# A change to a kernel

A Trainium2 kernel in Tile. Each change is traced through the code before it is run; then its result is given, and at the end why.

## The inputs

From the reference program:

~~~python
D_MODEL = 1024
BATCH = 1
SEQ = 512
DEPTH = 2
CHUNK = 64
Q_BLOCK = 128
PLE_DIM = 256
RMS_EPS = 1e-6
SB_HEADS = 8
SB_HEAD_DIM = 64
SB_WIDTH = SB_HEADS * SB_HEAD_DIM
DA_HEADS = 4
DA_HEAD_DIM = 64
DA_V_DIM = 2 * DA_HEAD_DIM
DA_QK_WIDTH = DA_HEADS * 2 * DA_HEAD_DIM
DA_WIDTH = DA_HEADS * DA_V_DIM
ROPE_THETA = 500000.0
ROPE_DIM = DA_HEAD_DIM // 4
N_GROUPS = 4
EXPERTS_PER_GROUP = 8
N_EXPERTS = N_GROUPS * EXPERTS_PER_GROUP
TOP_K = 2
EXPERT_HIDDEN = 256
MOE_BLOCK = 256
IN_SIZES = (SB_WIDTH, SB_WIDTH, SB_WIDTH, DA_QK_WIDTH, DA_QK_WIDTH, DA_WIDTH, D_MODEL, D_MODEL)
IN_WIDTH = sum(IN_SIZES)
IN_OFFSETS = tuple(int(o) for o in np.cumsum(IN_SIZES)[:-1])
DEPTH_2 = 1
EPS = 1e-6
D_FF = 2816
MLA_HEADS = 8
MLA_Q_RANK = 384
MLA_KV_RANK = 256
MLA_NOPE = 64
MLA_ROPE = 32
MLA_V = 64
MLA_THETA = 10000.0
MLA_WIDTH = MLA_HEADS * MLA_V
DIL_HEADS = 8
DIL_HEAD_DIM = 64
DIL_PATTERNS = ((128, 1), (512, 4), (2048, 16))
DIL_WIDTH = DIL_HEADS * DIL_HEAD_DIM
def setup_inputs(seed=0):
    out = dict(first_inputs(seed))
    for name, value in second_inputs(seed + 1).items():
        if name != "x":
            out[name + "_2"] = value
    return out
def setup_inputs(seed=0):
    import zlib
    import numpy as np
    out = dict(_drawn_inputs(seed))
    spreads = {}
    factors = {'b_router_group': 3.806, 'g_ple': 4.359, 'q_norm_g_2': 6.069, 'ffn2_post_g_2': 3.583}
    for name, (base, spread) in spreads.items():
        noise = np.random.default_rng([zlib.crc32(name.encode()), seed]).standard_normal(out[name].shape)
        drawn = base * np.exp(spread * noise) if base else spread * noise
        out[name] = __import__('jax').numpy.asarray(drawn.astype(out[name].dtype))
    for name, factor in factors.items():
        out[name] = (out[name] * factor).astype(out[name].dtype)
    return out
~~~

## The kernel

This version passes the check below. Parts that the changes do not touch are left out, as marked.

~~~python
import math
from contextlib import ExitStack
from itertools import chain
import ml_dtypes
import numpy as np
import concourse.bass as bass
from concourse import mybir
F = mybir.dt.float32
R = mybir.dt.float32r
BF = mybir.dt.bfloat16
I32 = mybir.dt.int32
U32 = mybir.dt.uint32
AF = mybir.ActivationFunctionType
ALU = mybir.AluOpType
AX = mybir.AxisListType
S = 512
NT = 4
D = 1024
KT = 8
DEPTH = 2
EPS = 1e-6
NE = 32
CAP = 64
ROUNDS = S // CAP
NRAW, NMORE = 3, 2
NSPLIT, MSPLIT = 2, 3
NEGBIG = -1e30
BF16 = ml_dtypes.bfloat16
def _inv(theta, half):
    return (1.0 / (np.float32(theta) ** (np.arange(half, dtype=np.float32) / np.float32(half)))).astype(np.float32)
INV1 = (np.float32(500000.0) ** (-np.arange(0, 16, 2, dtype=np.float32) / np.float32(16))).astype(np.float32)
INV2 = _inv(500000.0, 8)
INVM = _inv(10000.0, 16)
def _cols(v):
    return np.ascontiguousarray(v.reshape(-1, 128).T)
def _stat(w, kt):
    m = w.shape[1] // 128
    return w.reshape(kt, 128, m, 128).transpose(2, 1, 0, 3).reshape(m, 128, kt * 128)
def _mov(w, kt):
    n = w.shape[1]
    return w.reshape(kt, 128, n).transpose(1, 0, 2).reshape(128, kt * n)
def _pair(a, b):
    return np.concatenate([a, b], axis=-1)
# ... lines 44 to 56 left out
    tiles = lambda a: a.reshape(NT, 128, S).transpose(1, 0, 2)
# ... lines 58 to 60 left out
def layouts(i):
# ... lines 62 to 67 left out
    vec, at = [], {}
    def col(name, v):
        c = _cols(v)
        at[name] = (sum(x.shape[1] for x in vec), c.shape[1])
        vec.append(c)
# ... lines 73 to 86 left out
    two = lambda t: t.reshape(-1, 2, 128, t.shape[2]).transpose(0, 2, 1, 3).reshape(-1, 128, 2 * t.shape[2])
# ... lines 88 to 108 left out
        ex.append(np.concatenate([gu, dn], axis=2).reshape(NE, 128, 3, 2048).transpose(0, 2, 1, 3))
# ... lines 110 to 134 left out
    return o, at
def weave(*parts):
    live = [[g, n, 0] for g, n in parts]
    while live:
        w = min(live, key=lambda w: (w[2] + 0.5) / w[1])
        w[2] += 1
        if next(w[0], live) is live:
            live.remove(w)
class Pool:
    def __init__(self, pool, bufs):
        self.pool, self.bufs = pool, bufs
    def tile(self, shape, dt, tag, name, bufs=1):
        return self.pool.tile(shape, dt, tag=tag, name=name, bufs=self.bufs.get(tag, bufs))
class Ahead:
    def __init__(self, b, gain=None, back=None, keep=None):
        self.b, self.gain, self.back, self.keep = b, gain, back, keep
        self.xs, self.xg, self.t = [], [], 0
    def tile(self, x, square=True, quick=False):
        b, nc, t = self.b, self.b.nc, self.t
        if self.gain is not None:
            g = b.g(self.gain)[:, t:t + 1]
            hi, lo = b.pair()
            if self.keep is None:
                if quick:
                    nc.vector.tensor_scalar(hi, x, g, None, op0=ALU.mult)
                else:
                    nc.scalar.activation(hi, x, AF.Copy, scale=g)
                nc.vector.scalar_tensor_tensor(lo, x, g, hi.bitcast(F), op0=ALU.mult, op1=ALU.subtract)
            else:
                f = self.keep.tile([128, S], F, tag="xg", name=b.name("xg"), bufs=KT)
                nc.vector.tensor_scalar(f, x, g, None, op0=ALU.mult)
                b.parts(f, hi, lo)
                self.xg.append(f)
            self.xs.append((hi, lo))
        if self.back is not None:
            nc.sync.dma_start(self.back[:, t], x)
        self.t += 1
        if square:
            self.square(t, x)
    def square(self, t, x):
        b, nc = self.b, self.b.nc
        if t == 0:
            self.sum = b.kp.tile([128, S], F, tag="ssq", name=b.name("ssq"), bufs=1)
            nc.scalar.activation(self.sum, x, AF.Square)
        else:
            sq = b.kp.tile([128, S], F, tag="ta", name=b.name("sq"), bufs=2)
            nc.scalar.activation(sq, x, AF.Square)
            if t == KT - 1:
                self.sums = [self.sum, sq]
            else:
                nc.vector.tensor_add(self.sum, self.sum, sq)
    def rstd(self):
        return self.b.rstd(self.sums, D)
class Store:
    def __init__(self, b, out):
        self.b, self.out, self.t = b, out, 0
    def square(self, t, x):
        pass
    def tile(self, x, square=True, quick=False):
        self.b.nc.sync.dma_start(self.out[:, self.t], x)
        self.t += 1
class Build:
    def __init__(self, tc, I, at, taps=None):
        self.tc, self.nc, self.I, self.at, self.taps = tc, tc.nc, I, at, taps
        self.ctx = ExitStack()
        self.uid = 0
        self.cp = self.ctx.enter_context(tc.tile_pool(name="const", bufs=1))
        self.pp = self.ctx.enter_context(tc.tile_pool(name="psum", bufs=1, space=bass.MemoryType.PSUM))
        self.used = [0] * 8
        self.banks(acc=2, s=3, t=3)
        self.dp = self.ctx.enter_context(tc.tile_pool(name="dram", bufs=1, space=bass.MemoryType.DRAM))
        self.xp = self.ctx.enter_context(tc.tile_pool(name="acts", bufs=1))
        self.wp = self.ctx.enter_context(tc.tile_pool(name="weights", bufs=1))
        self.kp = self.ctx.enter_context(tc.tile_pool(name="work", bufs=1))
        self.more, self.turn, self.sturn = None, 0, 0
# ... lines 210 to 212 left out
    def name(self, s):
        self.uid += 1
        return f"{s}_{self.uid}"
    def table(self, which):
        ins = self.nc.scalar.preload_act_table_set(which)
        for i in self.set_users:
            self.order(ins, i)
        if self.set_load is not None and not self.set_users:
            self.order(ins, self.set_load)
        self.set_users, self.set_load = [], ins
    def order(self, later, earlier):
        self.tc.add_manual_dep(later.ins, earlier.ins.name,
                               mybir.DependencyInfo(mybir.DependencyClass.NoSync, mybir.DependencyReason.DATA),
                               reason="table sets")
    def act(self, out, in_, func, **kw):
        ins = self.nc.scalar.activation(out, in_, func, **kw)
        self.order(ins, self.set_load)
        self.set_users.append(ins)
        return ins
    def tap(self, name, ap):
        if self.taps and name in self.taps:
            self.nc.sync.dma_start(self.taps[name], ap)
    def pool(self, ctx, name, side="left", **bufs):
        return Pool(ctx.enter_context(self.tc.tile_pool(name=self.name(name), bufs=1, side=side, reuse_waits="tile")), bufs)
    def xtile(self, name="x"):
        return self.xp.tile([128, S], F, tag="x", name=self.name(name), bufs=KT)
    def pair(self, name="xs"):
        return (self.xp.tile([128, S], R, tag="xh", name=self.name(name + "h"), bufs=KT),
                self.xp.tile([128, S], R, tag="xl", name=self.name(name + "l"), bufs=KT))
    def banks(self, **n):
        banks = iter(range(8))
        self.rings = {tag: [next(banks) for _ in range(k)] for tag, k in n.items()}
        self.rings["wide"] = self.rings["acc"] + self.rings["s"]
    def acc(self):
        return self.ps("wide" if self.wide else "acc")
    def ps(self, tag):
        bank = min(self.rings[tag], key=lambda i: self.used[i])
        self.used[bank] = max(self.used) + 1
        return self.pp.tile([128, 512], F, tag=f"bank{bank}", name=self.name(tag), bufs=1)
    def load(self, ap, ring=None):
# ... lines 253 to 257 left out
        if ring == "more" or (ring is None and self.more is not None and self.turn >= NRAW):
            t = self.more.tile([128, 2048], F, tag="more", name=self.name("more"), bufs=NMORE)
        else:
            t = self.wp.tile([128, 2048], F, tag="raw", name=self.name("raw"), bufs=NRAW)
# ... lines 262 to 264 left out
    def split(self, raw, c0, n, lo_eng=None):
        pool, bufs = self.wp, NSPLIT
        if self.more is not None:
            self.sturn = (self.sturn + 1) % (NSPLIT + MSPLIT)
            if self.sturn >= NSPLIT:
                pool, bufs = self.more, MSPLIT
        hi = pool.tile([128, 1024], R, tag="whi", name=self.name("whi"), bufs=bufs)
        lo = pool.tile([128, 1024], R, tag="wlo", name=self.name("wlo"), bufs=bufs)
        src = raw[:, c0:c0 + n]
        self.nc.scalar.copy(hi[:, :n], src)
        (lo_eng or self.nc.vector).tensor_sub(lo[:, :n], src, hi[:, :n].bitcast(F))
        return hi, lo
    def parts(self, src, hi, lo, hi_eng=None, lo_eng=None):
        if (hi_eng or self.nc.scalar) is self.nc.scalar:
            self.nc.scalar.copy(hi, src)
        else:
            hi_eng.tensor_copy(hi, src)
        (lo_eng or self.nc.vector).tensor_sub(lo, src, hi.bitcast(F))
    def mm3(self, out, wh, wl, xh, xl, first, last):
        mm = self.nc.tensor.matmul
        mm(out, wh, xh, start=first, stop=False)
        mm(out, wh, xl, start=False, stop=False)
        mm(out, wl, xh, start=False, stop=last)
    def constants(self):
        nc, cp = self.nc, self.cp
        T = lambda shape, dt, name: cp.tile(shape, dt, name=name)
        def ld(name, dt=F, once=False):
            ap = self.I[name]
            t = T(list(ap.shape), dt, "in_" + name) if not once else self.kp.tile([128, 512], F, tag="ta", name=name, bufs=2)
            t = t[:, :ap.shape[1]]
            (nc.scalar if name == "vec" else nc.sync).dma_start(t, ap)
            return t
# ... lines 297 to 300 left out
        self.identb, self.notbefore, self.later = kb[:, 0:128], kb[:, 128:256], kb[:, 256:384]
# ... lines 302 to 305 left out
        self.negtri, self.before = T([128, 128], R, "negtri"), T([128, 128], R, "before")
        self.negones, self.onesr = T([128, 128], R, "negones"), T([128, 128], R, "onesr")
# ... lines 308 to 312 left out
    def lambdas(self):
        nc = self.nc
        lam = self.kp.tile([128, 512], F, tag="ta", name="lam", bufs=2)
        nc.sync.dma_start(lam, self.I["lam"])
        for l in range(DEPTH):
# ... lines 318 to 320 left out
            sm = self.cp.tile([128, 2], F, name=f"lamsm{l}")
            nc.vector.tensor_reduce(sm, pr, axis=AX.X, op=ALU.add)
            self.act(sm, sm, AF.Exp)
            lm = self.cp.tile([128, 2], F, name=f"lam{l}")
# ... lines 325 to 328 left out
    def angles(self, name, pos, inv, sign, rows, tile):
        nc = self.nc
        ang, ps = tile(F), tile(I32)
# ... lines 332 to 340 left out
        d = self.dp.tile([128, 2, S], F, name=self.name("angles"))
# ... lines 342 to 344 left out
    def table_of(self, name, pool):
        t = pool.tile([128, 2, S], F, tag="tab" + name, name=self.name("tab"))
        self.nc.sync.dma_start(t, self.tabs[name])
        return t[:, 0], t[:, 1]
# ... lines 349 to 368 left out
    def g(self, name):
        a, n = self.at[name]
        return self.vec[:, a:a + n]
    def newton(self, m, shape):
        nc, pool = self.nc, self.kp
        i = pool.tile(shape, I32, tag="nwi", name=self.name("nwi"), bufs=2)
        y = pool.tile(shape, F, tag="nwy", name=self.name("nwy"), bufs=4)
        a = pool.tile(shape, F, tag="nwa", name=self.name("nwa"), bufs=2)
        nc.vector.tensor_scalar(i, m.bitcast(I32), 1, None, op0=ALU.arith_shift_right)
        V = nc.vector
        V.tensor_scalar(y.bitcast(I32), i, -1.0, float(0x5f374908), op0=ALU.mult, op1=ALU.add)
        V.scalar_tensor_tensor(a, y, -0.501 * 0.375, y, op0=ALU.mult, op1=ALU.mult)
        V.tensor_mul(a, a, m)
        V.scalar_tensor_tensor(y, a, 1.50187414 * 0.375, y, op0=ALU.add, op1=ALU.mult)
        V.scalar_tensor_tensor(a, y, 64 / 9, y, op0=ALU.mult, op1=ALU.mult)
        V.tensor_mul(a, a, m)
        V.scalar_tensor_tensor(a, a, -10 / 3, a, op0=ALU.add, op1=ALU.mult)
        V.scalar_tensor_tensor(y, a, 5.0, y, op0=ALU.add, op1=ALU.mult)
        return y
    def rstd(self, sums, n):
        nc, pool = self.nc, self.kp
        pm = self.ps("t")
        for i, ssum in enumerate(sums):
            for t in range(NT):
                nc.tensor.matmul(pm[:, t:t + 1], ssum[:, t * 128:(t + 1) * 128], self.ones[:, 0:1], start=(i == 0 and t == 0),
                                 stop=(i == len(sums) - 1), skip_group_check=True)
        m = pool.tile([128, NT], F, tag="rm", name=self.name("rm"), bufs=2)
        nc.vector.tensor_scalar(m, pm[:, 0:NT], 1.0 / n, EPS, op0=ALU.mult, op1=ALU.add)
        return self.newton(m, [128, NT])
    def spread(self, rcol, pool=None, tag="rb", scale=1.0):
        nc = self.nc
        pb = self.ps("t")
        for t in range(NT):
            nc.tensor.matmul(pb[:, t * 128:(t + 1) * 128], rcol[:, t:t + 1].to_broadcast([128, 128]), self.ident, start=True, stop=True)
        out = (pool or self.kp).tile([128, 512], F, tag=tag, name=self.name(tag), bufs=1 if pool else 2)
        nc.scalar.activation(out, pb, AF.Copy, scale=scale)
        return out
    def dense(self, acc, raw, c0, kt, xs, k0=0, first=True, last=True):
        done = 0
        while done < kt:
            n = min(kt - done, 8)
            wh, wl = self.pieces.pop((id(raw), c0), None) or self.split(raw, c0 + done * 128, n * 128)
            for j in range(n):
                k = done + j
                xh, xl = xs[k0 + k]
                s = slice(j * 128, (j + 1) * 128)
                self.mm3(acc, wh[:, s], wl[:, s], xh, xl, first and k == 0, last and k == kt - 1)
            done += n
    def both_dense(self, accs, raw, xs):
        ws = [self.pieces.pop((id(raw), i * 1024), None) or self.split(raw, i * 1024, 1024) for i in range(2)]
        for k in range(KT):
            for acc, (wh, wl) in zip(accs, ws):
                s = slice(k * 128, (k + 1) * 128)
                self.mm3(acc, wh[:, s], wl[:, s], *xs[k], k == 0, k == KT - 1)
    def to_tokens(self, acc, pool):
        nc = self.nc
        raw = pool.tile([128, 512], F, tag="tsp", name=self.name("raw2"), bufs=2)
        nc.scalar.copy(raw, acc)
        pt = self.ps("t")
        for t in range(NT):
            s = slice(t * 128, (t + 1) * 128)
            nc.tensor.transpose(pt[:, s], raw[:, s], self.ident)
        return pt
    def values(self, pt, rcol, hi, lo):
        nc = self.nc
        for t in range(NT):
            src = pt[:, t * 128:(t + 1) * 128]
            h, l = hi(t), lo(t)
            if len(h.shape) == 3:
                src = src.rearrange("p (a b) -> p a b", a=h.shape[1])
            nc.scalar.activation(h, src, AF.Copy, scale=rcol[:, t:t + 1])
            nc.vector.scalar_tensor_tensor(l, src, rcol[:, t:t + 1], h.bitcast(F), op0=ALU.mult, op1=ALU.subtract)
    def roped(self, acc, scale, rb, tab, pool, tag):
        nc = self.nc
        T = lambda t: pool.tile([128, 512], F, tag=t, name=self.name(t), bufs=3)
        f, c = T("tsp"), T("ta")
        nc.vector.scalar_tensor_tensor(f, acc, scale, rb, op0=ALU.mult, op1=ALU.mult)
        pb = self.ps("t")
        nc.tensor.matmul(pb, self.swap, f, start=True, stop=True)
        nc.gpsimd.tensor_mul(c, f, tab[0])
        nc.vector.tensor_mul(f, pb, tab[1])
        nc.vector.tensor_add(f, f, c)
        return self.both(f, pool, tag)
    def both(self, f, pool, tag):
        hi = pool.tile([128, 512], R, tag=tag + "h", name=self.name(tag + "h"), bufs=4)
        lo = pool.tile([128, 512], R, tag=tag + "l", name=self.name(tag + "l"), bufs=4)
        self.parts(f, hi, lo, lo_eng=self.nc.gpsimd)
        return hi, lo
    def stick(self, b, q, k, vs, h, pool, y, o):
        nc = self.nc
        (qh, ql), (kh, kl) = q, k
        p = slice(b, b + 64)
        sps = {}
        ws = {}
        for kt in reversed(range(NT)):
            c0 = kt * 128
            n = S - c0
            kk, qq = slice(c0, c0 + 128), slice(c0, S)
            z = self.ps("s")[:, :n]
            self.mm3(z, kh[p, kk], kl[p, kk], qh[p, qq], ql[p, qq], True, True)
            nc.tensor.matmul(z[:, 0:128], self.identb, self.notbefore, start=False, stop=True, skip_group_check=True)
            ta = pool.tile([128, 512], F, tag="ta", name=self.name("ta"), bufs=2)[:, :n]
            nc.scalar.activation(ta, z, AF.Abs)
            self.act(ta, ta, AF.Exp, scale=-1.0)
            self.act(ta, ta, AF.Ln, bias=1.0)
            sp = pool.tile([128, 512], F, tag="tsp", name=self.name("tsp"), bufs=2)[:, :n]
            nc.vector.scalar_tensor_tensor(sp, z, 0.0, ta, op0=ALU.max, op1=ALU.add)
            sh = pool.tile([128, n], R, tag=f"sph{kt}", name=self.name("sph"), bufs=1)
            sl = pool.tile([128, n], R, tag=f"spl{kt}", name=self.name("spl"), bufs=1)
            self.parts(sp, sh, sl, hi_eng=nc.vector)
            sps[kt] = (sh, sl)
            mm = nc.tensor.matmul
            for x in (sh, sl):
                mm(z, self.negtri, x, start=False, stop=(kt == NT - 1 and x is sl), skip_group_check=True)
            for k2 in range(kt + 1, NT):
                for x in sps[k2]:
                    mm(z[:, (k2 - kt) * 128:], self.negones, x, start=False, stop=(k2 == NT - 1 and x is sps[k2][1]),
                       skip_group_check=True)
            w = pool.tile([128, 512], F, tag="tw", name=self.name("tw"), bufs=2)[:, :n]
            self.act(w, z, AF.Exp)
            if not o:
                o.append(self.ps("o"))
            mm(o[0][p, c0:], vs[kt][:, h * 64:(h + 1) * 64], w, start=(kt == NT - 1), stop=(kt == 0), skip_group_check=True)
            if kt == 0:
                o.append(b)
                if len(o) == 3:
                    nc.scalar.copy(y, o[0])
            yield
    def differential(self, q, k, vs, lam, gs, pool, y):
        nc = self.nc
        mm = nc.tensor.matmul
        (qh, ql), (kh, kl) = q, k
        at = [pool.tile([128, 512], F, tag="u", name=self.name("at"), bufs=12) for _ in range(NT)]
        for qt in range(NT):
            n = 128 * (qt + 1)
            qq = slice(qt * 128, n)
            es = []
            st = pool.tile([128, 4], F, tag="dst", name=self.name("dst"), bufs=3)
            for m in range(2):
                p = slice(m * 64, m * 64 + 64)
                s = self.ps("s")[:, :n]
                self.mm3(s, qh[p, qq], ql[p, qq], kh[p, :n], kl[p, :n], True, True)
                mm(s[:, n - 128:], self.identb, self.later, start=False, stop=True, skip_group_check=True)
                nc.vector.tensor_reduce(st[:, m:m + 1], s, axis=AX.X, op=ALU.max, negate=True)
                e = pool.tile([128, 512], F, tag="ta", name=self.name("ta"), bufs=2)[:, :n]
                self.act(e, s, AF.Exp, bias=st[:, m:m + 1], accum_out=st[:, 2 + m:3 + m])
                es.append(e)
            rs = pool.tile([128, 2], F, tag="drs", name=self.name("drs"), bufs=2)
            nc.vector.reciprocal(rs, st[:, 2:4])
            nc.vector.tensor_mul(rs[:, 1:2], rs[:, 1:2], lam)
            nc.vector.tensor_scalar(es[1], es[1], rs[:, 1:2], None, op0=ALU.mult)
            a = pool.tile([128, 512], F, tag="tsp", name=self.name("tsp"), bufs=2)[:, :n]
            nc.vector.scalar_tensor_tensor(a, es[0], rs[:, 0:1], es[1], op0=ALU.mult, op1=ALU.add)
            pt = self.ps("t")
            for kt in range(qt + 1):
                nc.tensor.transpose(pt[:, kt * 128:(kt + 1) * 128], a[:, kt * 128:(kt + 1) * 128], self.ident)
            for kt in range(qt + 1):
                nc.scalar.copy(at[kt][:, qq], pt[:, kt * 128:(kt + 1) * 128])
            yield
        o = self.ps("t")
        for kt in range(NT):
            c = slice(kt * 128, S)
            mm(o[:, c], vs[kt], at[kt][:, c], start=(kt == 0), stop=(kt == NT - 1), skip_group_check=True)
        of = pool.tile([128, 512], F, tag="tw", name=self.name("tw"), bufs=2)
        nc.scalar.copy(of, o)
        sq = pool.tile([128, 512], F, tag="ta", name=self.name("ta"), bufs=2)
        nc.scalar.activation(sq, of, AF.Square)
        r = self.rstd([sq], 128)
        rb = self.spread(r, pool, "rbsub")
        nc.vector.scalar_tensor_tensor(y, of, gs, rb, op0=ALU.mult, op1=ALU.mult)
    def merge(self, ya, yb, back, pool, gates, branches, tile_of, rb, bias=None):
        nc = self.nc
        ys = []
        for src in (ya, yb):
            for m in range(4):
                hi = pool.tile([128, S], R, tag="yh", name=self.name("yh"), bufs=8)
                lo = pool.tile([128, S], R, tag="yl", name=self.name("yl"), bufs=8)
                self.parts(src[m], hi, lo)
                ys.append((hi, lo))
        x = [self.xtile() for _ in range(KT)]
# ... lines 549 to 553 left out
        for m in range(KT):
# ... lines 555 to 557 left out
            t = []
            for i, yy in enumerate((ys[:4], ys[4:])):
                acc = tile_of(ga, i)
                g = self.sigmoid_of(acc, rb, pool, None if bias is None else bias[:, i * KT + m:i * KT + m + 1])
                acc2 = self.acc()
                self.dense(acc2, br, (m % 2) * 1024 + i * 512, 4, yy)
# ... lines 564 to 566 left out
            hi = pool.tile([128, S], R, tag="mgh", name=self.name("mgh"), bufs=KT)
            lo = pool.tile([128, S], R, tag="mgl", name=self.name("mgl"), bufs=KT)
            self.parts(t[0], hi, lo)
            merged.append((hi, lo))
        return x, merged
    def mixer1(self, l, pre, back):
        nc, tc = self.nc, self.tc
        with ExitStack() as c0:
          with ExitStack() as c:
            pool = self.pool(c, "mix", ta=3, tsp=4, tw=2, **{f"sp{i}{k}": 2 for i in "hl" for k in range(NT)})
            W = self.I["w_in"][l]
# ... lines 578 to 580 left out
            def tile_of(raw, half):
                acc = self.acc()
                self.dense(acc, raw, half * 1024, KT, xs)
                return acc
            U = lambda: pool.tile([128, 512], F, tag="u", name=self.name("u"), bufs=12)
            def values(c0, vs):
                vs += [U() for _ in range(NT)]
                for m in range(4):
                    if m % 2 == 0:
                        raw = self.load(W[c0 + m // 2])
                    pt = self.to_tokens(tile_of(raw, m % 2), pool)
                    for t in range(NT):
                        nc.scalar.activation(vs[t][:, m * 128:(m + 1) * 128], pt[:, t * 128:(t + 1) * 128], AF.Copy,
                                             scale=r[:, t:t + 1])
                    yield
            va, vb = [], []
            weave((values(0, va), 4))
            if l == 0:
                self.table("silu_and_others")
                self.angles("1", "pos", 0, 2, 3, lambda dt: pool.tile([128, 512], dt, tag="u", name=self.name("an"), bufs=12))
            self.table("natural_log_exp_and_others")
            if l == 0:
                self.lambdas()
            ya = [self.xtile("ya") for _ in range(4)]
            yb = [self.xtile("yb") for _ in range(4)]
            gs = pool.tile([128, 1], F, tag="gs", name=self.name("gs"), bufs=1)
            nc.vector.tensor_scalar(gs, self.g(f"g_subln{l}"), 1.0 - (0.8 - 0.6 * math.exp(-0.3 * l)), None, op0=ALU.mult)
            qks, qk2s, tab = {}, {}, []
            def queries(m):
                raw = self.load(W[2 + m])
                qk = qks[m] = []
                for i, sc in enumerate((0.125, 1.0)):
                    acc = tile_of(raw, i)
                    f = pool.tile([128, 512], F, tag="tsp", name=self.name("qkf"), bufs=2)
                    nc.vector.scalar_tensor_tensor(f, acc, sc, rb, op0=ALU.mult, op1=ALU.mult)
                    qk.append(self.both(f, pool, "qk"))
                    yield
                if m == 0:
                    tab.extend(self.table_of("1", pool))
                    yield from values(10, vb)
                raw = self.load(W[6 + m])
                qk = qk2s[m] = []
                for i, sc in enumerate((0.125, 1.0)):
                    qk.append(self.roped(tile_of(raw, i), sc, rb, tab, pool, "rk"))
                    yield
            self.banks(acc=2, s=4, t=1, o=1)
            weave((queries(0), 8))
            for m in range(4):
                ms = slice(m * 128, (m + 1) * 128)
                o = []
                parts = [(self.stick(64 * i, *qks[m], va, 2 * m + i, pool, ya[m], o), 4) for i in range(2)]
                parts.append((self.differential(*qk2s[m], [v[:, ms] for v in vb], self.lam[l], gs, pool, yb[m]), 4))
                if m < 3:
                    parts.append((queries(m + 1), 4))
                weave(*parts)
          self.banks(acc=2, s=3, t=3)
          nxt = self.before_experts(l)
          with ExitStack() as c:
            pool = self.pool(c, "br")
            x, merged = self.merge(ya, yb, back, pool, lambda m: self.load(W[12 + m]), lambda m: self.load(self.I["w_br"][l, m]),
                                   tile_of, rb)
            for m in range(KT):
# ... lines 643 to 647 left out
                nxt.tile(x[m])
            self.wide = False
        return x, nxt
    def before_experts(self, l):
        nc = self.nc
        V = nc.vector
        self.ce = ExitStack()
        early = self.pool(self.ce, "early", "right")
        B = lambda shape, dt, tag, bufs=1: early.tile(shape, dt, tag=tag, name=self.name(tag), bufs=bufs)
# ... lines 657 to 666 left out
    def moe(self, l, x, pre, nxt):
        with ExitStack() as c:
            self.more = self.pool(c, "more")
            self.turn = -1
            with ExitStack() as c2:
                gates, rows = self.experts(l, pre, c2)
            emb = self.embed(l, c)
            pre = Ahead(self, f"g_ple{l}")
            self.combine(x, gates, rows, pre)
            self.ple(l, x, emb, pre, nxt)
            self.more = None
        return x
    def experts(self, l, pre, c):
        nc, tc = self.nc, self.tc
        mm = nc.tensor.matmul
        V = nc.vector
        W = self.I["w_ex"]
        pool = self.pool(c, "tok")
        P = lambda shape, dt, tag, bufs=1: pool.tile(shape, dt, tag=tag, name=self.name(tag), bufs=bufs)
        gates = self.kp.tile([128, 2, NT], F, tag="gates", name=self.name("gates"), bufs=1)
        wr, fold36 = self.router
        xg, xs = pre.xg, pre.xs
        with ExitStack() as c2:
            late = self.pool(c2, "late")
            T = lambda shape, dt, tag, bufs=1: late.tile(shape, dt, tag=tag, name=self.name(tag), bufs=bufs)
# ... lines 692 to 694 left out
            for t in range(KT):
                mm(pl, wr[:, t], xs[t][0], start=(t == 0), stop=False)
                mm(pl, wr[:, t], xs[t][1], start=False, stop=(t == KT - 1))
            lf = T([128, S], F, "lf")
            nc.scalar.copy(lf, pl)
            pt = self.ps("t")
            for t in range(NT):
                mm(pt[:, t * 36:(t + 1) * 36], lf[0:72, t * 128:(t + 1) * 128], fold36[0:72], start=True, stop=True)
            L = T([128, NT, 36], F, "L")
            for t in range(NT):
                V.scalar_tensor_tensor(L[:, t], pt[:, t * 36:(t + 1) * 36], r[:, t:t + 1], self.brt[:, l * 36:(l + 1) * 36],
                                       op0=ALU.mult, op1=ALU.add)
            G, E = L[:, :, 0:4], L[:, :, 4:36]
            ramp = T([128, 36], F, "ramp")
# ... lines 709 to 714 left out
            def first(src, n, ra, mx, tag):
                V.tensor_reduce(mx, src, axis=AX.X, op=ALU.max)
                o = T([128, NT, n], F, tag)
                V.tensor_tensor(o, src, cur(mx, n), op=ALU.is_equal)
                V.tensor_mul(o, o, row(ra))
                V.tensor_reduce(st[:, 7], o, axis=AX.X, op=ALU.max)
                V.tensor_tensor(o, o, cur(st[:, 7], n), op=ALU.is_equal)
                return o
# ... lines 723 to 779 left out
        rows = self.dp.tile([2 * S, D], F, name=self.name("rows"))
        ep = self.pool(c, "exp")
        P = lambda shape, dt, tag, bufs=1: ep.tile(shape, dt, tag=tag, name=self.name(tag), bufs=bufs)
# ... lines 783 to 790 left out
        def gather(n, rk):
# ... lines 792 to 796 left out
            xe = [self.xp.tile([128, n, 128], R, tag=tags[0], name=self.name("xe"), bufs=KT) for k in range(KT)]
# ... lines 798 to 813 left out
            return oh, xe, steps()
        def expert(xe, raws, hs, y, act):
            acc = self.ps("acc")
            for k in range(KT):
# ... lines 818 to 841 left out
        def places(oh, i, col, n):
            pi = self.ps("t")
            for t in range(NT):
                mm(pi[:, 0:2], oh[:, t, i:i + 2].rearrange("p e s -> p (e s)"), col(t), start=(t == 0), stop=(t == NT - 1))
            idx = P([128, 1], I32, "idx", 3)
            for j in range(n):
                ss = slice(j * CAP, (j + 1) * CAP)
                V.tensor_scalar(idx[ss], pi[ss, j:j + 1], -1.0, 4096.0, op0=ALU.mult, op1=ALU.add)
            return idx
        def scatter(y, idx):
            n = y.shape[0]
            s = nc.gpsimd.indirect_dma_start(out=rows, out_offset=bass.IndirectOffsetOnAxis(ap=idx[0:n, :1], axis=0),
                                             in_=y, in_offset=None, bounds_check=2 * S - 1, oob_is_err=False)
            for o in scat:
                tc.declare_no_dep(s.ins, o.ins, reason="each slot has a row of its own")
            scat.append(s)
        GR = 4
# ... lines 859 to 881 left out
        for _ in nxt[2]:
# ... lines 883 to 899 left out
    def combine(self, x, gates, rows, nxt):
        nc = self.nc
        mm = nc.tensor.matmul
        with ExitStack() as c:
            pool = self.pool(c, "comb")
            dg = pool.tile([128, NT, 2, 128], F, tag="dgg", name=self.name("dgg"))
# ... lines 906 to 908 left out
            for t in range(NT):
                yt = pool.tile([128, 2, D], F, tag="yt", name=self.name("yt"), bufs=3)
                nc.sync.dma_start(yt, rows[t * 256:(t + 1) * 256].rearrange("(p k) d -> p k d", k=2))
                for half in range(2):
# ... lines 913 to 921 left out
                    if t == NT - 1:
                        for j in range(4):
                            nxt.tile(x[half * 4 + j])
    def kept(self):
        return self.dp.tile([128, KT, S], F, name=self.name("back"))
    def sigmoid_of(self, acc, rb, pool, bias=None):
        g = pool.tile([128, S], F, tag="tg", name=self.name("tg"), bufs=4)
        self.nc.vector.tensor_mul(g, acc, rb)
        if bias is None:
            self.act(g, g, AF.Sigmoid)
        else:
            self.act(g, g, AF.Sigmoid, bias=bias)
        return g
    def embed(self, l, c):
# ... lines 936 to 938 left out
        ps = []
        for t in range(2):
            pf = pool.tile([128, S], F, tag="pf", name=self.name("pf"), bufs=2)
            nc.sync.dma_start(pf, self.I["pT"][l, :, t])
            hi = pool.tile([128, S], R, tag="ph", name=self.name("ph"), bufs=2)
            lo = pool.tile([128, S], R, tag="pl", name=self.name("pl"), bufs=2)
# ... lines 945 to 947 left out
        for m in range(KT):
            acc = self.acc()
            self.dense(acc, pw, m * 256, 2, ps)
            e = pool.tile([128, S], F, tag="emb", name=self.name("emb"), bufs=KT)
# ... lines 952 to 955 left out
    def ple(self, l, x, emb, pre, nxt):
        nc = self.nc
        with ExitStack() as c:
# ... lines 959 to 962 left out
            for m in range(KT):
# ... lines 964 to 968 left out
                nxt.tile(x[m])
            self.wide = False
    def final_norm(self, x, pre, nxt):
        rb = self.spread(pre.rstd())
        g = self.g("g_final")
        for t in range(KT):
            self.nc.vector.scalar_tensor_tensor(x[t], x[t], g[:, t:t + 1], rb, op0=ALU.mult, op1=ALU.mult)
            nxt.tile(x[t])
    def post_norm(self, x, f, pre, gname, half, nxt):
        nc = self.nc
        rb = self.spread(pre.rstd(), scale=0.5 if half else 1.0)
        g = self.g(gname)
        for t in range(KT):
            nc.vector.scalar_tensor_tensor(f[t], f[t], g[:, t:t + 1], rb, op0=ALU.mult, op1=ALU.mult)
            (nc.gpsimd if t % 2 == 0 and t else nc.vector).tensor_add(x[t], x[t], f[t])
            nxt.tile(x[t], False, t < 2)
        for t in range(KT):
            nxt.square(t, x[t])
    def ffn(self, x, n, pre, nxt):
        nc = self.nc
        V = nc.vector
        NH = 22
        with ExitStack() as c:
# ... lines 992 to 997 left out
            for m in range(NH):
# ... lines 999 to 1005 left out
                a = self.kp.tile([128, S], F, tag="ta", name=self.name("a"), bufs=2)
# ... lines 1007 to 1010 left out
                hi = pool.tile([128, S], R, tag="hh", name=self.name("hh"), bufs=NH)
                lo = pool.tile([128, S], R, tag="hl", name=self.name("hl"), bufs=NH)
                self.parts(a, hi, lo)
                hs.append((hi, lo))
            if n == "ffn1":
                for a in (("m", "pos_2", 5, 6, None), ("2", "pos_2", 1, 2, 3)):
                    self.angles(*a, lambda dt: pool.tile([128, 512], dt, tag="an", name=self.name("an"), bufs=5))
            fs, sums = [], Ahead(self)
            for m in range(KT):
# ... lines 1020 to 1023 left out
                f = self.xp.tile([128, S], F, tag="xh", name=self.name("f"), bufs=KT)
# ... lines 1025 to 1029 left out
    def softmax_head(self, q, k, rows, vst, h, scale, pool, y, yb, cnt=None, neg=None):
        nc = self.nc
        V = nc.vector
        mm = nc.tensor.matmul
        (qh, ql), (kh, kl) = q, k
        T = lambda shape, dt, tag, bufs: pool.tile(shape, dt, tag=tag, name=self.name(tag), bufs=bufs)
# ... lines 1036 to 1073 left out
    def mixer2(self, pre, back, nxt):
        nc, tc = self.nc, self.tc
        V = nc.vector
        with ExitStack() as c0:
          xs = pre.xs
          with ExitStack() as c:
# ... lines 1080 to 1083 left out
            T = lambda shape, dt, tag, bufs: pool.tile(shape, dt, tag=tag, name=self.name(tag), bufs=bufs)
            M = lambda shape, dt, tag, bufs: mla.tile(shape, dt, tag=tag, name=self.name(tag), bufs=bufs)
            MK = lambda shape, dt, tag, bufs: mlak.tile(shape, dt, tag=tag, name=self.name(tag), bufs=bufs)
            U = lambda shape: T(shape, R, "u", 8)
# ... lines 1088 to 1090 left out
            def tile_of(raw, half):
                acc = self.acc()
                self.dense(acc, raw, half * 1024, KT, xs)
                return acc
            cs, norms = {}, {}
            for m in range(6):
# ... lines 1097 to 1104 left out
                if m != 2:
# ... lines 1106 to 1108 left out
                    if t == 0:
                        ssq = self.kp.tile([128, S], F, tag="ssq", name=self.name("ssq"), bufs=1)
# ... lines 1111 to 1115 left out
                    hi, lo = (M([128, S], R, "cs", 6) if m > 2 else self.xp.tile([128, S], R, tag="x", name=self.name("cs"), bufs=KT)
# ... lines 1117 to 1138 left out
            def store(pt, rc, vst, m):
                self.values(pt, rc, lambda t: vst[t][m // 2][:, 2 * (m % 2):2 * (m % 2) + 2, 0:64],
                            lambda t: vst[t][m // 2][:, 2 * (m % 2):2 * (m % 2) + 2, 64:128])
# ... lines 1142 to 1149 left out
            def split96(f, A=T):
                hi, lo = A([128, S], R, "qkh", 4), A([128, S], R, "qkl", 4)
                self.parts(f[r96], hi[r96], lo[r96], lo_eng=nc.gpsimd)
                return hi, lo
            def queries(m):
                acck = self.acc()
                self.dense(acck, ukv, m * 256, 2, cs["kv"])
                yield
                for i in range(2):
                    h = 2 * m + i
                    kf = T([128, S], F, "tsp", 3)
                    p = slice(64 * i, 64 * i + 64)
                    V.tensor_mul(kf[0:64], acck[p], rkb[p])
                    nc.gpsimd.tensor_copy(kf[64:96], kr[64:96])
                    ks[h] = split96(kf, MK)
                    acc = self.acc()
                    self.dense(acc, uq[h // 4], (h % 4) * 384, 3, cs["q"])
                    yield
                    qf = T([128, S], F, "tsp", 3)
                    V.tensor_mul(qf, acc, rqb)
                    t1 = T([128, S], F, "ta", 3)
                    nc.gpsimd.tensor_mul(t1[64:96], qf[96:128], sinr[96:128])
                    V.tensor_mul(qf[64:96], qf[64:96], cosr[64:96])
                    V.tensor_add(qf[64:96], qf[64:96], t1[64:96])
                    qs[h] = split96(qf)
                    yield
            def head(h):
                return self.softmax_head(qs[h], ks[h], r96, vst, h, 96 ** -0.5, pool, oa[h // 2], 64 * (h % 2)), 4
# ... lines 1178 to 1184 left out
            M = lambda shape, dt, tag, bufs: dil.tile(shape, dt, tag=tag, name=self.name(tag), bufs=bufs)
# ... lines 1186 to 1189 left out
            def values():
                for m in range(4):
                    if m % 2 == 0:
                        raw = self.load(self.I["m_d"][4 + m // 2])
                    store(self.to_tokens(tile_of(raw, m % 2), pool), r, vst2, m)
                    yield
            def queries2(m):
                raw = self.load(self.I["m_d"][m])
                qk = qks[m] = []
                for i, sc in enumerate((0.125, 1.0)):
                    qk.append(self.roped(tile_of(raw, i), sc, rb, tab, pool, "qk"))
                    yield
            def head2(m, i):
                return self.softmax_head(*qks[m], slice(64 * i, 64 * i + 64), vst2, 2 * m + i, 1.0, pool, ob[m], 64 * i,
                                         cnt, neg), 4
# ... lines 1205 to 1207 left out
            M2 = lambda shape, dt, tag, bufs: dil2.tile(shape, dt, tag=tag, name=self.name(tag), bufs=bufs)
# ... lines 1209 to 1217 left out
          with ExitStack() as c:
# ... lines 1219 to 1222 left out
            for m in range(KT):
# ... lines 1224 to 1227 left out
                f = self.xp.tile([128, S], F, tag="xh", name=self.name("f"), bufs=KT)
# ... lines 1229 to 1234 left out
def program(tc, I, O, at, taps=None, stop=None):
    b = Build(tc, I, at, taps)
    nc = tc.nc
    with b.ctx:
# ... lines 1239 to 1249 left out
        def begin(pre):
            for t in range(KT):
                pre.tile(x[t], False)
            for t in range(KT):
                pre.square(t, x[t])
            return pre
        def second(x, pre):
            back = b.kept()
            nxt = Ahead(b, "mix_pre_g", back)
            b.ffn(x, "ffn1", pre, nxt)
            pre = Ahead(b, "ffn2_pre_g")
            x = b.mixer2(nxt, back, pre)
            b.ffn(x, "ffn2", pre, Store(b, O["out"]))
# ... lines 1263 to 1283 left out
def kernel(**inputs):
# ... lines 1285 to 1287 left out
    lay, at = layouts({k: np.asarray(v) for k, v in inputs.items()})
    nc = bacc.Bacc("TRN2", target_bir_lowering=False, num_devices=1)
    I = {k: nc.dram_tensor(f"in_{k}_dram", v.shape, mybir.dt.from_np(v.dtype), kind="ExternalInput").ap()
         for k, v in lay.items()}
    O = {"out": nc.dram_tensor("out_0_dram", (128, KT, S), F, kind="ExternalOutput").ap()}
# ... lines 1293 to 1298 left out
~~~

## The check

Each version is built for the chip and then run in the instruction-level simulator with its race detector on. The run must end, and the outputs must be finite and agree with the reference within bounds. A version can fail by a data race, a semaphore race, a deadlock, NaN or inf, wrong values, a read of memory that it has not written, or a refusal by the build. The simulator fills memory that was never written with NaN and refuses most reads of bytes that still belong to an earlier tile. Tile gives a tile its slot at its first write; tiles of one tag take their slots in the order in which the code first writes them, while other ready work may be reordered; a deadlock over slots is found when the kernel is built.

## Change 1, to the kernel above

~~~diff
--- before.py
+++ after.py
@@ -454,46 +454,50 @@
         lo = pool.tile([128, 512], R, tag=tag + "l", name=self.name(tag + "l"), bufs=4)
         self.parts(f, hi, lo, lo_eng=self.nc.gpsimd)
         return hi, lo
-    def stick(self, b, q, k, vs, h, pool, y, o):
-        nc = self.nc
+    def sticks(self, q, k, vs, m, pool, y):
+        nc = self.nc
+        mm = nc.tensor.matmul
         (qh, ql), (kh, kl) = q, k
-        p = slice(b, b + 64)
+        o = self.ps("o")
         sps = {}
-        ws = {}
         for kt in reversed(range(NT)):
             c0 = kt * 128
             n = S - c0
             kk, qq = slice(c0, c0 + 128), slice(c0, S)
-            z = self.ps("s")[:, :n]
-            self.mm3(z, kh[p, kk], kl[p, kk], qh[p, qq], ql[p, qq], True, True)
-            nc.tensor.matmul(z[:, 0:128], self.identb, self.notbefore, start=False, stop=True, skip_group_check=True)
-            ta = pool.tile([128, 512], F, tag="ta", name=self.name("ta"), bufs=2)[:, :n]
-            nc.scalar.activation(ta, z, AF.Abs)
-            self.act(ta, ta, AF.Exp, scale=-1.0)
-            self.act(ta, ta, AF.Ln, bias=1.0)
-            sp = pool.tile([128, 512], F, tag="tsp", name=self.name("tsp"), bufs=2)[:, :n]
-            nc.vector.scalar_tensor_tensor(sp, z, 0.0, ta, op0=ALU.max, op1=ALU.add)
-            sh = pool.tile([128, n], R, tag=f"sph{kt}", name=self.name("sph"), bufs=1)
-            sl = pool.tile([128, n], R, tag=f"spl{kt}", name=self.name("spl"), bufs=1)
-            self.parts(sp, sh, sl, hi_eng=nc.vector)
-            sps[kt] = (sh, sl)
-            mm = nc.tensor.matmul
-            for x in (sh, sl):
-                mm(z, self.negtri, x, start=False, stop=(kt == NT - 1 and x is sl), skip_group_check=True)
-            for k2 in range(kt + 1, NT):
-                for x in sps[k2]:
-                    mm(z[:, (k2 - kt) * 128:], self.negones, x, start=False, stop=(k2 == NT - 1 and x is sps[k2][1]),
-                       skip_group_check=True)
-            w = pool.tile([128, 512], F, tag="tw", name=self.name("tw"), bufs=2)[:, :n]
-            self.act(w, z, AF.Exp)
-            if not o:
-                o.append(self.ps("o"))
-            mm(o[0][p, c0:], vs[kt][:, h * 64:(h + 1) * 64], w, start=(kt == NT - 1), stop=(kt == 0), skip_group_check=True)
-            if kt == 0:
-                o.append(b)
-                if len(o) == 3:
-                    nc.scalar.copy(y, o[0])
-            yield
+            for heads in ((0, 1),) if n <= 256 else ((0,), (1,)):
+                w = len(heads) * n
+                z = self.ps("s")[:, :w]
+                cols = {h: slice(i * n, i * n + n) for i, h in enumerate(heads)}
+                for h, c in cols.items():
+                    p = slice(64 * h, 64 * h + 64)
+                    for i, (a, b) in enumerate(((kh, qh), (kh, ql), (kl, qh))):
+                        mm(z[:, c], a[p, kk], b[p, qq], start=(i == 0 and c.start == 0), stop=False, skip_group_check=True)
+                    mm(z[:, c.start:c.start + 128], self.identb, self.notbefore, start=False, stop=True, skip_group_check=True)
+                ta = pool.tile([128, 512], F, tag="ta", name=self.name("ta"), bufs=2)[:, :w]
+                nc.scalar.activation(ta, z, AF.Abs)
+                self.act(ta, ta, AF.Exp, scale=-1.0)
+                self.act(ta, ta, AF.Ln, bias=1.0)
+                sp = pool.tile([128, 512], F, tag="tsp", name=self.name("tsp"), bufs=2)[:, :w]
+                nc.vector.scalar_tensor_tensor(sp, z, 0.0, ta, op0=ALU.max, op1=ALU.add)
+                sh = pool.tile([128, w], R, tag=f"sph{kt}", name=self.name("sph"), bufs=2 // len(heads))
+                sl = pool.tile([128, w], R, tag=f"spl{kt}", name=self.name("spl"), bufs=2 // len(heads))
+                self.parts(sp, sh, sl, hi_eng=nc.vector)
+                for x in (sh, sl):
+                    mm(z, self.negtri, x, start=False, stop=True, skip_group_check=True)
+                for h, c in cols.items():
+                    for k2 in range(kt + 1, NT):
+                        for x in sps[h, k2]:
+                            mm(z[:, c.start + (k2 - kt) * 128:c.stop], self.negones, x, start=False, stop=True,
+                               skip_group_check=True)
+                    sps[h, kt] = sh[:, c], sl[:, c]
+                e = pool.tile([128, 512], F, tag="tw", name=self.name("tw"), bufs=2)[:, :w]
+                self.act(e, z, AF.Exp)
+                for h, c in cols.items():
+                    v = vs[kt][:, (2 * m + h) * 64:(2 * m + h + 1) * 64]
+                    mm(o[64 * h:64 * h + 64, c0:], v, e[:, c], start=(kt == NT - 1), stop=(kt == 0), skip_group_check=True)
+                if kt == 0 and heads[-1]:
+                    nc.scalar.copy(y, o)
+                yield
     def differential(self, q, k, vs, lam, gs, pool, y):
         nc = self.nc
         mm = nc.tensor.matmul
@@ -502,14 +506,25 @@
         for qt in range(NT):
             n = 128 * (qt + 1)
             qq = slice(qt * 128, n)
-            es = []
+            es, ss = [], []
             st = pool.tile([128, 4], F, tag="dst", name=self.name("dst"), bufs=3)
+            share = n <= 256
             for m in range(2):
                 p = slice(m * 64, m * 64 + 64)
-                s = self.ps("s")[:, :n]
-                self.mm3(s, qh[p, qq], ql[p, qq], kh[p, :n], kl[p, :n], True, True)
+                i = share * m
+                if not i:
+                    bank = self.ps("s")
+                s = bank[:, i * n:(i + 1) * n]
+                for j, (a, b) in enumerate(((qh, kh), (qh, kl), (ql, kh))):
+                    mm(s, a[p, qq], b[p, :n], start=(i + j == 0), stop=False, skip_group_check=True)
                 mm(s[:, n - 128:], self.identb, self.later, start=False, stop=True, skip_group_check=True)
-                nc.vector.tensor_reduce(st[:, m:m + 1], s, axis=AX.X, op=ALU.max, negate=True)
+                if not share:
+                    nc.vector.tensor_reduce(st[:, m:m + 1], s, axis=AX.X, op=ALU.max, negate=True)
+                elif m:
+                    nc.vector.tensor_reduce(st[:, 0:2], bank[:, :2 * n].rearrange("p (m n) -> p m n", m=2), axis=AX.X,
+                                            op=ALU.max, negate=True)
+                ss.append(s)
+            for m, s in enumerate(ss):
                 e = pool.tile([128, 512], F, tag="ta", name=self.name("ta"), bufs=2)[:, :n]
                 self.act(e, s, AF.Exp, bias=st[:, m:m + 1], accum_out=st[:, 2 + m:3 + m])
                 es.append(e)
@@ -573,7 +588,7 @@
         nc, tc = self.nc, self.tc
         with ExitStack() as c0:
           with ExitStack() as c:
-            pool = self.pool(c, "mix", ta=3, tsp=4, tw=2, **{f"sp{i}{k}": 2 for i in "hl" for k in range(NT)})
+            pool = self.pool(c, "mix", ta=3, tsp=4, tw=2, **{f"sp{i}{k}": (2, 2, 1, 1)[k] for i in "hl" for k in range(NT)})
             W = self.I["w_in"][l]
             xs = pre.xs
             r = pre.rstd()
@@ -627,8 +642,7 @@
             weave((queries(0), 8))
             for m in range(4):
                 ms = slice(m * 128, (m + 1) * 128)
-                o = []
-                parts = [(self.stick(64 * i, *qks[m], va, 2 * m + i, pool, ya[m], o), 4) for i in range(2)]
+                parts = [(self.sticks(*qks[m], va, m, pool, ya[m]), 6)]
                 parts.append((self.differential(*qk2s[m], [v[:, ms] for v in vb], self.lam[l], gs, pool, yb[m]), 4))
                 if m < 3:
                     parts.append((queries(m + 1), 4))
~~~

### Trace

1. Hunks in order.
   - `stick` becomes `sticks`. One generator handles both heads of a pair. It uses tags `ta`, `tsp`, `sph{kt}`, `spl{kt}`, `tw`, ring `s` and ring `o`. For n <= 256 both heads sit side by side in one `s` bank.
   - `differential`: for n <= 256 both maps share one `s` bank and one `tensor_reduce`; the Exp calls move to a second loop.
   - `mixer1` pool: `sp{h,l}{k}` bufs go from 2 each to (2, 2, 1, 1).
   - `mixer1` call site: one part with count 6 replaces two parts with count 4.

2. Loop shapes in `sticks`. kt=3: n=128, heads (0,1), w=256, `cols` {0: 0:128, 1: 128:256}. kt=2: n=256, w=512, {0: 0:256, 1: 256:512}, which is exactly one 2 KiB bank. kt=1: n=384, heads (0,) then (1,), each at 0:384. kt=0: n=512, again one head at a time. Yields number 1+1+2+2 = 6, matching the count given to `weave`.

3. Can head 1's missing start lose data or add to stale data? The start is `i == 0 and c.start == 0`. At kt=2 head 0's first product starts and clears the bits of the whole bank over all four quadrants (128 output partitions). Head 0 then sets columns 0:256. Head 1's first product has start False, finds 256:512 clear and overwrites; its next two products add. The Trainium skill's PSUM page gives this idiom: first_mm only on the first matmul of the bank, with later groups on disjoint columns. At kt=1 head 1 has `c.start` 0 in a fresh bank, so it starts for itself.

4. Do two row tiles write one bank at once? Head 0 contracts partitions 0:64 and head 1 contracts 64:128, and both write all quadrants of the same bank. The skill warns that TensorE writes from different row tiles into one bank x quadrant collide, and queue order alone does not suffice across row tiles. Program order at kt=3 is three products on rows 0:64, then `mm(z[:, c.start:c.start + 128], self.identb, self.notbefore, ...)`, then three products on rows 64:128, then `identb` again. The `identb` product must give 128 output rows through an identity, so it contracts 128 partitions and occupies both row halves. Head 0's products are never adjacent to head 1's. The full-array product shares rows with each, and matmuls start and finish in program order. The filling of `kb` is left out, but the identity's role fixes its height. The exposure is therefore broken by this line, though it remains the most delicate place.

5. The rest of the accumulation. `mm(z, self.negtri, x, ...)` spans w columns with x of [128, w]; all bits are set there, so it adds for both heads. For kt=2, k2=3 the target is `c.start + 128 : c.stop`, 128 columns, and `sps[h, 3]` is `sh[:, c]` of 128 columns. For kt=1: k2=2 targets 128:384 (256 columns) against the 256-wide slice; k2=3 targets 256:384 against 128. For kt=0: 128:512, 256:512 and 384:512 take 384, 256 and 128. Without `c.stop`, head 0's target would have run into head 1's columns; the code has it.

6. Does any column read before a stop matter? At kt=2 columns 128:256 receive only stop=False products before Abs. On the chip last_mm has no effect, and every new matmul carries `skip_group_check=True`. The removed code also read columns 0:128 after `negtri` with stop False at kt=2, so the reader depends on data order rather than on the flag.

7. Output accumulation. `o[64 * h:64 * h + 64, c0:]` receives n columns from `e[:, c]`. Start at kt=3 clears quadrants 0-1 for head 0 and 2-3 for head 1, separately. At kt=2 columns 384:512 add and 256:384 overwrite. These are column tiles on different partitions of one bank, which the skill allows at the same time. The copy to y waits for kt == 0 with `heads[-1]` equal to 1, after both heads' last products. `2 * m + h` picks the same v columns as the old h argument.

8. Slots of `sph`/`spl`. kt=3 and kt=2 each create one tile per pair, held until kt=0; one buffer suffices, because the next pair's generator starts only after `weave` ends. kt=1 and kt=0 create two tiles with bufs 2. Width held per family: 2·512 + 2·384 + 1·512 + 1·256 = 2560 columns, the same as 2·(512+384+256+128). No growth. The Python `bufs=2 // len(heads)` agrees with the override.

9. Could slots deadlock? Writers of the next pair's `sph3` wait for the `negones` products of the current kt=0, all earlier in code. Each z needs only earlier `sps`. `o` has one bank, and its previous reader is the previous pair's copy. `ta` has 3 slots: `differential` holds two `es` tiles inside one step and releases them through `a` before yielding, while `sticks` takes one per step.

10. `differential`, qt=0: share True, n=128. m=0: i=0, new bank, start on j=0. m=1: i=1, columns 128:256, start `1 + j == 0` always False. qt=1: columns 0:256 and 256:512. qt=2 and 3: i=0, two banks, each with its own start. Product pairs (qh,kh), (qh,kl), (ql,kh) match `mm3`. The full-height `identb` product again separates the two row halves.

11. The shared reduce views `bank[:, :2 * n]` as [128, 2, n], reduces X and writes `st[:, 0:2]`, shape [128, 2]; it has one PSUM input, legal for VectorE. It runs at m=1 after all products, and both Exp calls read their biases after it. Two of the four `s` banks are live in the unshared case, released by Exp with no dependency on a later z.

12. Names and leftovers: `qks[m]` unpacks to q, k; `va, m, pool, ya[m]` follow in the new signature. The old `o = []` list has no remaining printed user. Engines and operand types are those of the removed lines, only wider (at most 512).

13. Weighing: no fault was found. The riskiest new access is head 1's rows 64:128 writing the bank that head 0's rows 0:64 just wrote; the `identb` product between them closes it, and the single start handles the bits. The version is expected to pass, with the row-tile sharing as the residual risk.

Verdict before the run: it passes the check (chance of passing: 80 in 100).

### Result

The version failed with a data race.

~~~text
PsumBankConflict: PSUM bank conflict (core 0): PE WRITE(s_140_746) and the earlier PE WRITE(s_140_746) both use PSUM bank 5, partitions 0-31, and nothing orders them: the earlier instruction is PE instruction #336 and engine PE is only synchronized with PE instructions through #308. PSUM collision: two Tensor Engine matmuls from different row tiles (stationary operands at SBUF partitions 0 and 64, tiling mode 64x128) write the same PSUM bank quadrant (partitions 0-127 and 0-127) without ordering. The PE array runs different row tiles of one tiling mode concurrently; on trn2 this is NRT error 1004 (PSUM_COLLISION) at 4 or more fp32 columns per matmul and silently wrong sums at 1-2 columns.
Prior Instruction I-749 :  PE Matmult out=[dt.float32@s_140_746_set:[[512, 128], [1, 128]]] in=[dt.float32r@qkh_87_452_set+384:[[512, 64], [1, 128]], dt.float32r@qkl_94_488_set+384:[[512, 64], [1, 128]]] start_tensor_calc=False stop_tensor_calc=False tile_size=(64, 128) tile_position=(0, 0) 
Current Instruction I-751 :  PE Matmult out=[dt.float32@s_140_746_set+128:[[512, 128], [1, 128]]] in=[dt.float32r@qkh_87_452_set+33152:[[512, 64], [1, 128]], dt.float32r@qkh_93_487_set+33152:[[512, 64], [1, 128]]] start_tensor_calc=False stop_tensor_calc=False tile_size=(64, 128) tile_position=(64, 0)  update:S[PE_49]+=5
~~~

## Trying a fix

In bank 5, I-749 reads `qkl_94` and writes columns 0:128 of `s_140_746` from row tile (0, 0), the third product of head 0 at kt=3. I-751 reads partitions 64 up (33152 = 64·512 + 384) and writes columns 128:256 from row tile (64, 0), head 1's first. PE is synchronized only through #308, not #336. Step 4 trusted the `identb` product between them, but queue order does not order row tiles. The line `for heads in ((0, 1),) if n <= 256 else ((0,), (1,)):` set this off; `share` repeats it in `differential`. A repair needs a wait through another engine's access of the bank between the halves. Abs per head, and a reduce after map 0, supply it and keep the shared banks.

~~~diff
--- before.py
+++ after.py
@@ -469,4 +469,5 @@
                 z = self.ps("s")[:, :w]
                 cols = {h: slice(i * n, i * n + n) for i, h in enumerate(heads)}
+                ta = pool.tile([128, 512], F, tag="ta", name=self.name("ta"), bufs=2)[:, :w]
                 for h, c in cols.items():
                     p = slice(64 * h, 64 * h + 64)
@@ -474,6 +475,5 @@
                         mm(z[:, c], a[p, kk], b[p, qq], start=(i == 0 and c.start == 0), stop=False, skip_group_check=True)
                     mm(z[:, c.start:c.start + 128], self.identb, self.notbefore, start=False, stop=True, skip_group_check=True)
-                ta = pool.tile([128, 512], F, tag="ta", name=self.name("ta"), bufs=2)[:, :w]
-                nc.scalar.activation(ta, z, AF.Abs)
+                    nc.scalar.activation(ta[:, c], z[:, c], AF.Abs)
                 self.act(ta, ta, AF.Exp, scale=-1.0)
                 self.act(ta, ta, AF.Ln, bias=1.0)
@@ -519,5 +519,5 @@
                     mm(s, a[p, qq], b[p, :n], start=(i + j == 0), stop=False, skip_group_check=True)
                 mm(s[:, n - 128:], self.identb, self.later, start=False, stop=True, skip_group_check=True)
-                if not share:
+                if not i:
                     nc.vector.tensor_reduce(st[:, m:m + 1], s, axis=AX.X, op=ALU.max, negate=True)
                 elif m:
~~~

Tile orders two engines on one bank, so head 1 waits for head 0's Abs and map 1 for map 0's reduce; each reader waits for the earlier products. The joint reduce still writes both biases before either Exp. No tile or byte is added, though head 1's products now wait for a `ta` slot, freed by earlier code. The remaining risk is a bank dependency missed on disjoint columns, or a second fault behind the first; passing is likely. Chance of passing: 83 in 100.

The patched version passed the check.

The run confirms that nothing reported remains once Abs and the reduce stand between the halves; it was not run on a chip and tested neither hunk alone. The patch cures the fault. It gives up one Abs over both heads and the single reduce: where the maps share a bank, map 0's maximum is taken twice. "A repair needs a wait" is too strong: one bank per row tile would also do.

## Why change 1 failed

The Trainium skill's PSUM page decides it: different row tiles must not access one bank at the same time, and software has to order them. Before the change each head and each map took its own bank from `self.ps("s")`.

Harm on a chip is unclear. The skill measures error 1004 for such pairs at 4 or more columns. Whether a full-height `identb` matmul between them keeps them apart on a chip was not tested here.

The trace in hindsight. Step 4 found the right pair and the right warning, then closed it with "The exposure is therefore broken by this line". Its support, that matmuls start and finish in program order, is on the skill's pages, but it does not replace the software synchronization that the PSUM page asks for between row tiles.

Step 3's clearing of bits was right but settles accumulation only. Step 10 repeated the error for `differential` at qt=0 and qt=1; the first run printed only a report on `sticks`, so the fault in `differential` is inferred from the code. The patched version keeps the shared bank there and puts a reduce between the two maps. Step 13 repeated the false claim, "the `identb` product between them closes it", and ranked the actual fault as a residual risk.

To carry over. When a change packs matmuls of one tiling mode whose operands start at different SBUF partitions (0 and 64 here) into one PSUM bank quadrant, look for a real wait or an explicit drain between them, or give each row tile a bank of its own; neither disjoint columns nor a full-height matmul in between satisfied the check.
